# Merge-gate sigmoids moved to ScalarE's own function, with the top-k rounds and the background matmul fill rescheduled in the hybrid attention layer

A Trainium2 kernel in raw Bass, reviewed for correctness before it was run.

## The reference

~~~python
import jax, jax.numpy as jnp
from jax import lax
import numpy as np
D_MODEL = 1024
BATCH = 1
SEQ = 512
DEPTH = 1
HEAD_DIM = 64
DSA_HEADS = 8
DSA_LATENT = 128
IDX_HEADS = 8
IDX_DIM = 32
DSA_TOPK_MAX = 256
NSA_HEADS = 8
NSA_KV_HEADS = 2
NSA_GROUP = NSA_HEADS // NSA_KV_HEADS
CMP_LEN = 32
CMP_STRIDE = 16
CMP_HIDDEN = 128
SLC_LEN = 64
SLC_TOPN = 16
WINDOW = 512
FORCE_BONUS = 1e6
Q_BLOCK = 128
D_FF = 4 * D_MODEL
RMS_EPS = 1e-6
NEG_INF = -1e30
WIDTH_A = DSA_HEADS * HEAD_DIM
WIDTH_B = NSA_HEADS * HEAD_DIM
NSA_KV_W = NSA_KV_HEADS * HEAD_DIM
COL_SIZES = (WIDTH_A, DSA_LATENT, IDX_HEADS * IDX_DIM, IDX_DIM, IDX_HEADS,
             WIDTH_B, 6 * NSA_KV_W, 3 * NSA_HEADS, 2 * D_MODEL)
D_IN = WIDTH_A + DSA_LATENT + IDX_HEADS * IDX_DIM + IDX_DIM + IDX_HEADS + WIDTH_B + 6 * NSA_KV_W + 3 * NSA_HEADS + 2 * D_MODEL
kernel_name = "hybrid_dsa_nsa_gated_block"
def rms_norm(x, g):
    xf = x.astype(jnp.float32)
    y = xf * lax.rsqrt(jnp.mean(xf * xf, axis=-1, keepdims=True) + RMS_EPS)
    return (y * g.astype(jnp.float32)).astype(x.dtype)
def alibi_slopes(n_heads):
    return jnp.asarray(2.0 ** (-8.0 * np.arange(1, n_heads + 1) / n_heads), dtype=jnp.float32)
def masked_softmax(s, valid):
    p = jax.nn.softmax(jnp.where(valid, s, NEG_INF), axis=-1)
    return jnp.where(valid, p, 0.0)
def split_cols(a, sizes):
    out, start = [], 0
    for n in sizes:
        out.append(a[..., start:start + n])
        start += n
    return out
def to_blocks(a, nb):
    return a.reshape((a.shape[0], nb, Q_BLOCK) + a.shape[2:]).swapaxes(0, 1)
def from_blocks(a):
    a = a.swapaxes(0, 1)
    return a.reshape((a.shape[0], a.shape[1] * a.shape[2]) + a.shape[3:])
def dsa_mixer(q, c_kv, q_idx, k_idx, w_idx, g_q, g_k, g_lat, w_uk, w_uv):
    B, S = q.shape[0], q.shape[1]
    nb = S // Q_BLOCK
    topk = min(DSA_TOPK_MAX, S // 4)
    c = rms_norm(c_kv, g_lat)
    k = rms_norm(c @ w_uk, g_k)
    v = c @ w_uv
    q = rms_norm(q, g_q)
    w_idx = w_idx * (IDX_HEADS ** -0.5 * IDX_DIM ** -0.5)
    slopes = alibi_slopes(DSA_HEADS)
    bi = jnp.arange(B)[:, None, None]
    s_pos = jnp.arange(S)
    def block(args):
        qb, qib, wb, start = args
        t = start + jnp.arange(Q_BLOCK)
        logits = jnp.einsum('bthd,bsd->bths', qib, k_idx).astype(jnp.float32)
        score = jnp.einsum('bths,bth->bts', jax.nn.relu(logits), wb.astype(jnp.float32))
        score = jnp.where((s_pos[None, :] <= t[:, None])[None], score, -jnp.inf)
        _, idx = lax.top_k(score, topk)
        ks = k[bi, idx]
        vs = v[bi, idx]
        dist = (t[None, :, None] - idx).astype(jnp.float32)
        s = jnp.einsum('bthd,btkd->bthk', qb, ks).astype(jnp.float32) * (HEAD_DIM ** -0.5)
        s = s - slopes[None, None, :, None] * dist[:, :, None, :]
        p = masked_softmax(s, (dist >= 0)[:, :, None, :])
        return jnp.einsum('bthk,btkd->bthd', p.astype(vs.dtype), vs)
    starts = jnp.arange(nb, dtype=jnp.int32) * Q_BLOCK
    out = lax.map(block, (to_blocks(q, nb), to_blocks(q_idx, nb), to_blocks(w_idx, nb), starts))
    return from_blocks(out).reshape(B, S, WIDTH_A)
def nsa_mixer(q, kv, gates, g_q, g_kc, g_ks, g_kw, pe_cmp, phi_k1, phi_k2, phi_v1, phi_v2):
    B, S = q.shape[0], q.shape[1]
    KH, G, dh = NSA_KV_HEADS, NSA_GROUP, HEAD_DIM
    nb = S // Q_BLOCK
    scale = dh ** -0.5
    q = rms_norm(q.reshape(B, S, KH, G, dh), g_q)
    k_c, v_c, k_s, v_s, k_w, v_w = [a.reshape(B, S, KH, dh) for a in split_cols(kv, (NSA_KV_W,) * 6)]
    k_s = rms_norm(k_s, g_ks)
    k_w = rms_norm(k_w, g_kw)
    slopes = alibi_slopes(NSA_HEADS).reshape(KH, G)
    pos = jnp.arange(S)
    n_cmp = (S - CMP_LEN) // CMP_STRIDE + 1
    cmp_start = jnp.arange(n_cmp) * CMP_STRIDE
    blk_pos = cmp_start[:, None] + jnp.arange(CMP_LEN)[None, :]
    def compress(a, w1, w2):
        blocks = a[:, blk_pos] + pe_cmp[None, None, :, None, :]
        blocks = blocks.transpose(0, 1, 3, 2, 4).reshape(B, n_cmp, KH, CMP_LEN * dh)
        return jax.nn.gelu(blocks @ w1) @ w2
    kc = rms_norm(compress(k_c, phi_k1, phi_k2), g_kc)
    vc = compress(v_c, phi_v1, phi_v2)
    valid_c = (cmp_start + CMP_LEN - 1)[None, :] <= pos[:, None]
    s_c = jnp.einsum('bsgqd,bcgd->bsgqc', q, kc).astype(jnp.float32) * scale
    p_c = masked_softmax(s_c, valid_c[None, :, None, None, :])
    o_cmp = jnp.einsum('bsgqc,bcgd->bsgqd', p_c.astype(vc.dtype), vc)
    n_slc = S // SLC_LEN
    slc_start = jnp.arange(n_slc) * SLC_LEN
    overlap = ((cmp_start[:, None] < slc_start[None, :] + SLC_LEN)
               & (cmp_start[:, None] + CMP_LEN > slc_start[None, :])).astype(jnp.float32)
    imp = jnp.einsum('bsgqc,cj->bsgj', p_c, overlap)
    cur = pos // SLC_LEN
    blk = jnp.arange(n_slc)
    future = blk[None, :] > cur[:, None]
    forced = (blk[None, :] == 0) | (blk[None, :] == cur[:, None]) | (blk[None, :] == cur[:, None] - 1)
    imp = jnp.where(future[None, :, None, :], -jnp.inf,
                    imp + jnp.where(forced, FORCE_BONUS, 0.0)[None, :, None, :])
    n_top = min(SLC_TOPN, n_slc)
    _, sel = lax.top_k(imp, n_top)
    kb = k_s.reshape(B, n_slc, SLC_LEN, KH, dh).transpose(0, 3, 1, 2, 4)
    vb = v_s.reshape(B, n_slc, SLC_LEN, KH, dh).transpose(0, 3, 1, 2, 4)
    kw_pad = jnp.pad(k_w, ((0, 0), (WINDOW, 0), (0, 0), (0, 0)))
    vw_pad = jnp.pad(v_w, ((0, 0), (WINDOW, 0), (0, 0), (0, 0)))
    bi = jnp.arange(B)[:, None, None, None]
    gi = jnp.arange(KH)[None, None, :, None]
    win_len = WINDOW + Q_BLOCK
    def block(args):
        qb, selb, start = args
        t = start + jnp.arange(Q_BLOCK)
        ks = kb[bi, gi, selb]
        vs = vb[bi, gi, selb]
        kpos = selb[..., None] * SLC_LEN + jnp.arange(SLC_LEN)
        dist = (t[None, :, None, None, None] - kpos).astype(jnp.float32)
        s = jnp.einsum('btgqd,btgnld->btgqnl', qb, ks).astype(jnp.float32) * scale
        s = s - slopes[None, None, :, :, None, None] * dist[:, :, :, None]
        s = s.reshape(B, Q_BLOCK, KH, G, n_top * SLC_LEN)
        valid = (dist >= 0).reshape(B, Q_BLOCK, KH, 1, n_top * SLC_LEN)
        p = masked_softmax(s, valid).reshape(B, Q_BLOCK, KH, G, n_top, SLC_LEN)
        o_slc = jnp.einsum('btgqnl,btgnld->btgqd', p.astype(vs.dtype), vs)
        kw = lax.dynamic_slice_in_dim(kw_pad, start, win_len, axis=1)
        vw = lax.dynamic_slice_in_dim(vw_pad, start, win_len, axis=1)
        wpos = start - WINDOW + jnp.arange(win_len)
        wd = t[:, None] - wpos[None, :]
        wvalid = (wd >= 0) & (wd < WINDOW) & (wpos[None, :] >= 0)
        s_w = jnp.einsum('btgqd,bsgd->btgqs', qb, kw).astype(jnp.float32) * scale
        s_w = s_w - slopes[None, None, :, :, None] * wd.astype(jnp.float32)[None, :, None, None, :]
        p_w = masked_softmax(s_w, wvalid[None, :, None, None, :])
        o_win = jnp.einsum('btgqs,bsgd->btgqd', p_w.astype(vw.dtype), vw)
        return o_slc, o_win
    starts = jnp.arange(nb, dtype=jnp.int32) * Q_BLOCK
    o_slc, o_win = lax.map(block, (to_blocks(q, nb), to_blocks(sel, nb), starts))
    o_slc = from_blocks(o_slc)
    o_win = from_blocks(o_win)
    g = jax.nn.sigmoid(gates.reshape(B, S, KH, G, 3))
    o = g[..., 0:1] * o_cmp + g[..., 1:2] * o_slc + g[..., 2:3] * o_win
    return o.reshape(B, S, WIDTH_B)
def setup_inputs(seed: int = 0) -> dict:
    key = jax.random.key(seed)
    ks = jax.random.split(key, 24)
    f32 = jnp.float32
    L, dh = DEPTH, HEAD_DIM
    def nrm(k, shape, scale):
        return jax.random.normal(k, shape, f32) * scale
    def gain(k, n):
        return 1.0 + 0.05 * jax.random.normal(k, (DEPTH, n), f32)
    return {
        "x": nrm(ks[0], (BATCH, SEQ, D_MODEL), 1.0),
        "g_mix": gain(ks[1], D_MODEL),
        "w_in": nrm(ks[2], (L, D_MODEL, D_IN), D_MODEL ** -0.5),
        "g_q_a": gain(ks[3], dh),
        "g_k_a": gain(ks[4], dh),
        "g_lat_a": gain(ks[5], DSA_LATENT),
        "w_uk_a": nrm(ks[6], (L, DSA_LATENT, dh), DSA_LATENT ** -0.5),
        "w_uv_a": nrm(ks[7], (L, DSA_LATENT, dh), DSA_LATENT ** -0.5),
        "g_q_b": gain(ks[8], dh),
        "g_kc_b": gain(ks[9], dh),
        "g_ks_b": gain(ks[10], dh),
        "g_kw_b": gain(ks[11], dh),
        "pe_cmp_b": nrm(ks[12], (L, CMP_LEN, dh), 0.1),
        "phi_k1_b": nrm(ks[13], (L, CMP_LEN * dh, CMP_HIDDEN), (CMP_LEN * dh) ** -0.5),
        "phi_k2_b": nrm(ks[14], (L, CMP_HIDDEN, dh), CMP_HIDDEN ** -0.5),
        "phi_v1_b": nrm(ks[15], (L, CMP_LEN * dh, CMP_HIDDEN), (CMP_LEN * dh) ** -0.5),
        "phi_v2_b": nrm(ks[16], (L, CMP_HIDDEN, dh), CMP_HIDDEN ** -0.5),
        "w_up_a": nrm(ks[17], (L, WIDTH_A, D_MODEL), WIDTH_A ** -0.5),
        "w_up_b": nrm(ks[18], (L, WIDTH_B, D_MODEL), WIDTH_B ** -0.5),
        "w_out": nrm(ks[19], (L, D_MODEL, D_MODEL), D_MODEL ** -0.5),
        "g_mlp": gain(ks[20], D_MODEL),
        "w_ff1": nrm(ks[21], (L, D_MODEL, D_FF), D_MODEL ** -0.5),
        "w_ff2": nrm(ks[22], (L, D_FF, D_MODEL), D_FF ** -0.5),
    }
def reference(x, g_mix, w_in, g_q_a, g_k_a, g_lat_a, w_uk_a, w_uv_a, g_q_b, g_kc_b, g_ks_b, g_kw_b,
              pe_cmp_b, phi_k1_b, phi_k2_b, phi_v1_b, phi_v2_b, w_up_a, w_up_b, w_out, g_mlp, w_ff1, w_ff2):
    B, S = x.shape[0], x.shape[1]
    for l in range(DEPTH):
        h = rms_norm(x, g_mix[l])
        proj = h @ w_in[l]
        q_a, c_a, qi_a, ki_a, wi_a, q_b, kv_b, gate_b, gate_m = split_cols(proj, COL_SIZES)
        o_a = dsa_mixer(q_a.reshape(B, S, DSA_HEADS, HEAD_DIM), c_a,
                        qi_a.reshape(B, S, IDX_HEADS, IDX_DIM), ki_a, wi_a,
                        g_q_a[l], g_k_a[l], g_lat_a[l], w_uk_a[l], w_uv_a[l])
        o_b = nsa_mixer(q_b, kv_b, gate_b, g_q_b[l], g_kc_b[l], g_ks_b[l], g_kw_b[l],
                        pe_cmp_b[l], phi_k1_b[l], phi_k2_b[l], phi_v1_b[l], phi_v2_b[l])
        gate_a_m, gate_b_m = split_cols(gate_m, (D_MODEL, D_MODEL))
        merged = jax.nn.sigmoid(gate_a_m) * (o_a @ w_up_a[l]) + jax.nn.sigmoid(gate_b_m) * (o_b @ w_up_b[l])
        x = x + merged @ w_out[l]
        h2 = rms_norm(x, g_mlp[l])
        x = x + jnp.square(jax.nn.relu(h2 @ w_ff1[l])) @ w_ff2[l]
    return x
_drawn_inputs = setup_inputs
def setup_inputs(seed=0):
    import zlib
    import numpy as np
    out = dict(_drawn_inputs(seed))
    spreads = {}
    factors = {'g_q_a': 5.941,
     'g_k_a': 7.701,
     'g_lat_a': 3.301,
     'g_q_b': 8.0,
     'g_kc_b': 23.464,
     'g_ks_b': 8.0,
     'g_kw_b': 8.0,
     'pe_cmp_b': 3.113}
    for name, (base, spread) in spreads.items():
        noise = np.random.default_rng([zlib.crc32(name.encode()), seed]).standard_normal(out[name].shape)
        drawn = base * np.exp(spread * noise) if base else spread * noise
        out[name] = __import__('jax').numpy.asarray(drawn.astype(out[name].dtype))
    for name, factor in factors.items():
        out[name] = (out[name] * factor).astype(out[name].dtype)
    return out
~~~

## The kernel before

This version passed the check below.

Parts that the change does not touch are left out, as marked.

~~~python
from contextlib import ExitStack
import concourse.bass as bass
from concourse import mybir
F32 = mybir.dt.float32
F32R = mybir.dt.float32r
ALU = mybir.AluOpType
ACT = mybir.ActivationFunctionType
AX = mybir.AxisListType
P = 128
BANK = 512
SLC_LEN, SLC_TOPN, WINDOW, TOPK_MAX = 64, 16, 512, 256
CMP_LEN, CMP_STRIDE = 32, 16
EPS = 1e-6
MASKED = 1e33
FUTURE = -3.0e38
TAKEN = -3.4e38
FILL = ((2, 2, 2, 1), (2, 2, 2, 1), (1, 1, 1, 1), (2, 2, 2, 2))
TAIL = 6
GELU_IN, GELU_CUBE = 0.7978845608028654, 0.044715
class Banks:
    def __init__(self):
        self.uses = [0] * 8
        self.at = {}
    def use(self, key, bank):
        self.uses[bank] += 1
        self.at[key] = (bank, self.uses[bank])
    def __getitem__(self, key):
        return self.at[key]
def hybrid_layer(nc, x, g_mix, w_in, g_q_a, g_k_a, g_lat_a, w_uk_a, w_uv_a, g_q_b, g_kc_b, g_ks_b, g_kw_b,
                 pe_cmp_b, phi_k1_b, phi_k2_b, phi_v1_b, phi_v2_b, w_up_a, w_up_b, w_out, g_mlp, w_ff1, w_ff2,
                 out):
    _, S, D = x.shape
    DH = g_q_a.shape[1]
    LAT = g_lat_a.shape[1]
    WA, WB = w_up_a.shape[1], w_up_b.shape[1]
    H = WA // DH
    KH = 2
    G = H // KH
    IH, ID = 8, 32
    FF = w_ff1.shape[2]
    HID = phi_k1_b.shape[2]
    TT = S // P
    KT = D // P
    NCMP = (S - CMP_LEN) // CMP_STRIDE + 1
    CP = NCMP + 1
    TOPK = min(TOPK_MAX, S // 4)
    assert S == BANK and KT == 8 and TT == 4 and H == 8 and DH == 64 and LAT == P and HID == P and CP == 32
    assert min(SLC_TOPN, S // SLC_LEN) == S // SLC_LEN and WINDOW >= S and TOPK == P and WA == WB == 4 * P
    KVW = KH * DH
    Q_A = 0
    IDX = WA
    Q_B = IDX + LAT + IH * ID + ID + IH
    KV = Q_B + WB
    GATE_M = KV + 6 * KVW + 3 * H
    C_IDX, C_KV1, C_KV2, C_QB, C_QA = range(5)
    PROJ = [(IDX, Q_B - IDX), (KV, 3 * KVW), (KV + 3 * KVW, 3 * KVW + 3 * H), (Q_B, WB), (Q_A, WA)]
    def ktiles(w, n=None):
        return w.rearrange("(k p) n -> p k n", p=P)
    w_in_k, w_ff1_k, w_ff2_k = ktiles(w_in[0]), ktiles(w_ff1[0]), ktiles(w_ff2[0])
# ... lines 60 to 65 left out
    for m in (1, 0):
        for i in range(KT):
            if i % 2 == 0:
                c0 = GATE_M + m * D + i * P
                panels.append((w_in_k[:, :, c0:c0 + 2 * P], KT, 2 * P))
            tiles.append(("gate", m, i, len(panels) - 1, KT, i % 2 * P))
    for m in (1, 0):
        up_k = ktiles((w_up_a, w_up_b)[m][0])
        for i in range(KT):
            if i % 4 == 0:
                panels.append((up_k[:, :, i * P:(i + 4) * P], 4, BANK))
            tiles.append(("up", m, i, len(panels) - 1, 4, i % 4 * P))
    tile_at = {tile[:3]: t for t, tile in enumerate(tiles)}
    OUT0 = len(panels)
    for n in range(2):
        panels += [(w_out_k[:, 4 * hf:4 * hf + 4, n * BANK:(n + 1) * BANK], 4, BANK) for hf in range(2)]
    FF1 = len(panels)
    NFF1 = 2 * FF // BANK
    FF2 = FF1 + NFF1
    NFF2 = FF // P // 2
    assert FF1 % 2 == 0 and NFF1 % 4 == 0 and NFF2 % 2 == 0
    SLC, WIN, DSA = range(3)
    units = [(br, tt, h) for br in (SLC, WIN, DSA) for tt in range(TT) for h in range(H)]
    NU = len(units)
    T_LAG, PV_LAG = 2, 3
    script = []
    def step(*what):
        script.append(what)
    atoms = [(t, k) for t, tile in enumerate(tiles) for k in range(tile[4])]
    UP_A_ATOM = min(i for i, (t, _) in enumerate(atoms) if t == tile_at[("up", 0, 0)])
    next_atom = 0
    def fill(n, until=UP_A_ATOM):
        nonlocal next_atom
        for _ in range(min(n, until - next_atom)):
            t, k = atoms[next_atom]
            next_atom += 1
            step("tile", t, k)
            p = tiles[t][3]
            if k == tiles[t][4] - 1 and (t + 1 == len(tiles) or tiles[t + 1][3] != p):
                step("split", p + 2)
    rounds = [(tt, k) for tt in range(1, TT) for k in range(TOPK // 8)]
    late = {2 + 2 * tt: [("qaT", tt)] for tt in range(TT)}
    for tt in range(TT):
        s0 = (tt + 1) * H + PV_LAG + 1
        for i, kind in enumerate(("cmpS", "cmp_norm", "cmpPT", "cmpO")):
            late.setdefault(s0 + i, []).append((kind, tt))
        late.setdefault(2 * TT * H + PV_LAG + 2 + tt, []).append(("oT", 1, tt))
    for u in range(NU + PV_LAG):
        if u < NU:
            step("qk", u)
            if u >= 2 and rounds:
                step("topk", *rounds.pop(0))
        if 0 <= u - T_LAG < NU:
            step("pT", u - T_LAG)
        for what in late.pop(u, []):
            step(*what)
        fill(FILL[min(u // (TT * H), 3)][u // H % TT])
        if u >= PV_LAG:
            step("pv", u - PV_LAG)
            if u - PV_LAG == NU - 1:
                for tt in range(TT - 1):
                    step("oT", 0, tt)
            if u - PV_LAG == NU - 1 or u > PV_LAG and (u - PV_LAG) % H == 0:
                step("close", (u - PV_LAG) // H if u - PV_LAG == NU - 1 else (u - PV_LAG) // H - 1)
    assert not late and not rounds
    fill(TAIL)
    step("oT", 0, TT - 1)
    fill(len(atoms))
    fill(len(atoms), len(atoms))
    bank = Banks()
    bank.use("gains", 0)
    for tt in range(TT):
        for hf in range(2):
            bank.use(("hT", tt, hf), 2 * tt + hf)
    def use_set(prefix, s, count=4):
        for i in range(count):
            bank.use((*prefix, i), 4 * s + i % 4)
    use_set(("proj", C_IDX), 0)
    use_set(("proj", C_KV1), 1)
    use_set(("T_idx",), 0)
    use_set(("proj", C_KV2), 0)
    INDEX_UNITS = [(tt, h) for tt in range(1, TT) for h in range(IH)]
    use_set(("kv_a",), 1, 1)
    for i in range(4):
        bank.use(("cmpT", i), 4 + (1 + i) % 4)
    for g in range(KH):
        bank.use(("ksT", g), 4 + (5 + g) % 4)
    for u in range(len(INDEX_UNITS)):
        bank.use(("index", u), 4 + (7 + u) % 4)
    use_set(("proj", C_QB), 1)
    bank.use("kaT", 0)
    for g in range(KH):
        bank.use(("kwT", g), 1 + g)
    for t in range(2):
        bank.use(("hidden", t), (3 + t) % 4)
    use_set(("proj", C_QA), 0)
    for i in range(4):
        bank.use(("qbT", i), 4 + i)
    bank.use("kc", 4)
    bank.use("vc", 5)
    bank.use("kcT", 6)
    rings = {"O": (0, 1), "S": (2, 3), "PT": (4, 5), "tile": (6, 7)}
    turn = dict.fromkeys(rings, 0)
    def use_ring(ring, key):
        bank.use(key, rings[ring][turn[ring] % 2])
        turn[ring] += 1
    for kind, *a in script:
# ... lines 173 to 179 left out
        elif kind == "pT":
            use_ring("PT", ("PT", a[0]))
        elif kind == "pv" and a[0] % H == 0:
            use_ring("O", ("O", a[0] // H))
        elif kind == "tile" and a[1] == 0:
            use_ring("tile", ("tile", a[0]))
    for n in range(2):
        use_set(("out", n), n)
# ... lines 188 to 200 left out
    for c in range(5):
        halves += 1
        released[2 * c], released[2 * c + 1] = ("half", halves), ("full", ("proj", c, 3))
    for t, tile in enumerate(tiles):
        released[tile[3]] = ("full", ("tile", t))
    for n in range(2):
        halves += 1
        released[OUT0 + 2 * n], released[OUT0 + 2 * n + 1] = ("half", halves), ("full", ("out", n, 3))
    HALVES_FF1 = halves
    with ExitStack() as ctx:
        def sem(name):
            return ctx.enter_context(nc.semaphore(name))
        psum = ctx.enter_context(nc.psum_tensor("psum", [P, 8, BANK], F32))
# ... lines 214 to 219 left out
        K = 1024
# ... lines 221 to 234 left out
        R_GMIX, R_GMLP, R_LAT = 0, KT, 2 * KT
        R_QA, R_KA, R_QB, R_KS, R_KW, R_KC = range(2 * KT + 1, 2 * KT + 7)
        R_PE = 2 * KT + 7
        NG = R_PE + CMP_LEN // 2
# ... lines 239 to 250 left out
        NORMS = {}
# ... lines 252 to 276 left out
        Z = small + 4 * K
# ... lines 278 to 296 left out
        cT = place("cT", [P, S], Z + 89 * K)
        score_at = [None, 0, 2 * P, 5 * P]
        score = place("score", [P, 9 * P], Z + 95 * K)
        prob = place("prob", [P, 3, S], Z + 100 * K)
# ... lines 301 to 311 left out
        kc_dup = place("kc_dup", [CP * KH, 2, DH], Z + 38 * K + 512)
        merge = [[place(f"g{m}_{i}", [P, S], at) for i, at in enumerate(ats)] for m, ats in enumerate((
            [Z + k * K for k in (0, 2, 4, 6, 8, 10, 16, 18)],
            [Z + k * K for k in (20, 22, 57, 59, 61, 63)] + [small, small + 2 * K]))]
        oT_hi = [place(f"oT_hi{m}", [P, 4, S], Z + k * K, F32R) for m, k in enumerate((67, 24))]
        oT_lo = [place(f"oT_lo{m}", [P, 4, S], Z + k * K, F32R) for m, k in enumerate((48, 77))]
        mT_hi = place("mT_hi", [P, KT, S], Z + 32 * K, F32R)
        mT_lo = [place(f"mT_lo{i}", [P, S], Z + k * K, F32R) for i, k in enumerate((0, 2, 4, 6, 8, 10, 16, 18))]
        act = place("act", [P, FF // P, S], Z)
        a_hi = place("a_hi", [P, 2, 2 * S], Z + 64 * K, F32R)
        a_lo = place("a_lo", [P, 2, 2 * S], Z + 72 * K, F32R)
        assert base + Z + 112 * K <= nc.sbuf_usable_end
        bank_full = [sem(f"bank_full{b}") for b in range(8)]
        bank_drained = [sem(f"bank_drained{b}") for b in range(8)]
        stage_loaded = [sem(f"stage_loaded{i}") for i in range(2)]
        hi_done = sem("hi_done")
        split_done = sem("split_done")
        half_used = sem("half_used")
        ff2_used = sem("ff2_used")
        x_loaded = [sem(f"x_loaded{tt}") for tt in range(TT)]
        x_reloaded = sem("x_reloaded")
        gains_loaded = sem("gains_loaded")
        small_loaded = sem("small_loaded")
        phi1_loaded = sem("phi1_loaded")
        stored = sem("stored")
        consts = sem("consts")
        x_squared = sem("x_squared")
        x_var = sem("x_var")
        x_rstd = sem("x_rstd")
        x_scaled = sem("x_scaled")
        h_hi_done = sem("h_hi_done")
        h_lo_done = sem("h_lo_done")
        norm_squared = sem("norm_squared")
        norm_summed = sem("norm_summed")
        norm_rstd = sem("norm_rstd")
        ev_names = ["cn", "ki_dup", "cmp_dup", "ks_dup", "ka_dup", "kw_dup", "qb_n", "qa_n", "kc_dup", "gelu_in",
                    "tanh", "gelu", "gate_exp", "gate_b"]
        ev = {n: sem("ev_" + n) for n in ev_names}
        index_added = sem("index_added")
        score_masked = sem("score_masked")
        exp_done = sem("exp_done")
        pv_done = sem("pv_done")
        oT_hi_done = sem("oT_hi_done")
        mixed = sem("mixed")
        cmp_soft_in = sem("cmp_soft_in")
        cmp_exp = sem("cmp_exp")
        cmp_p = sem("cmp_p")
        m_hi_done = sem("m_hi_done")
        m_lo_done = sem("m_lo_done")
        relu_done = sem("relu_done")
        act_done = sem("act_done")
        a_hi_done = sem("a_hi_done")
        a_lo_done = sem("a_lo_done")
        y_done = sem("y_done")
        dve_chain = sem("dve_chain")
        pool_chain = sem("pool_chain")
        act_chain = sem("act_chain")
        def chained(eng, semaphore):
            count = [0]
            def link(ins):
                count[0] += 1
                ins.then_inc(semaphore, 1)
                eng.wait_ge(semaphore, count[0])
            return link
        def wait_full(eng, key):
            b, n = bank[key]
            eng.wait_ge(bank_full[b], n)
            return psum[:, b, :]
        def wait_drained(eng, key):
            b, n = bank[key]
            eng.wait_ge(bank_drained[b], n)
        def drained(ins, key):
            ins.then_inc(bank_drained[bank[key][0]], 1)
        def wait_released(eng, p):
            kind, what = released[p]
            if kind == "half":
                eng.wait_ge(half_used, what)
            else:
                wait_full(eng, what)
        def wait_pv(eng, u):
            if u % H == H - 1:
                wait_full(eng, ("O", u // H))
            else:
                eng.wait_ge(pv_done, u + 1 - u // H)
        SPLIT_SIZE = [k * n for _, k, n in panels] + [2048, 2048]
        def drains_probT(u):
            return "vector" if units[u][0] == DSA and u % 2 else "scalar"
        def round_oT(se, copy, m, tt):
            ps = wait_full(se, ("oT", m, tt))
            copy(oT_hi[m][:, :, tt * P:(tt + 1) * P], ps.rearrange("p (k t) -> p k t", k=4)).then_inc(oT_hi_done, 1)
        def weigh(ve, link, tt, ps, factor, key):
            o3 = ps.rearrange("p (h d) -> p h d", d=DH)
            link(nc.vector.tensor_tensor(o3, o3, factor[:, :, None].to_broadcast([P, H, DH]), ALU.mult))
            drained(nc.vector.tensor_tensor(o_b[:, tt, :], o_b[:, tt, :], ps, ALU.add), key)
            wait_drained(ve, key)
        def split_oT(ve, tt_op, m, tt):
            i = tt if m else TT + tt
            ps = wait_full(ve, ("oT", m, tt))
            ve.wait_ge(oT_hi_done, i + 1)
            tok = slice(tt * P, (tt + 1) * P)
            drained(tt_op(oT_lo[m][:, :, tok], ps.rearrange("p (k t) -> p k t", k=4),
                          oT_hi[m][:, :, tok].bitcast(F32), ALU.subtract), ("oT", m, tt))
        block = ctx.enter_context(nc.Block())
        @block.sync
        def _(sp):
            xv = x[0].rearrange("(t p) d -> p t d", p=P)
            for tt in range(TT):
                sp.dma_start(xt[:, tt, :], xv[:, tt, :]).then_inc(x_loaded[tt], 16)
                if tt == 0:
# ... lines 421 to 427 left out
                    for r, src in rows:
                        n = src.shape[0]
                        width = src.shape[1]
                        c0 = width if r in seen else 0
                        seen.add(r)
                        sp.dma_start(gain_rows[r:r + n, c0:c0 + width], src).then_inc(gains_loaded, 16)
            def load_panel(p):
# ... lines 435 to 530 left out
        CONSTS_ALL = 2 + 1 + 2 * H + 3 + 1
        @block.scalar
        def _(se):
            link = chained(se, act_chain)
            def copy(dst, src, scale=1.0):
                return nc.scalar.activation(dst, src, ACT.Copy, scale=scale)
            def round_panel(p):
# ... lines 538 to 540 left out
                n = SPLIT_SIZE[p]
                copy(w_hi[:, p % 2, 0:n], stage[:, p % 2, 0:n]).then_inc(hi_done, 1)
            def round_h(key, tt, hfl):
                i = 2 * tt + hfl
# ... lines 545 to 552 left out
            def drain_proj(c, dst):
                for tt in range(TT):
                    ps = wait_full(se, ("proj", c, tt))
                    drained(copy(dst[:, tt, :], ps[:, 0:PROJ[c][1]]), ("proj", c, tt))
            def drain_T(key, dst, gain=None):
                ps = wait_full(se, key)
                scale = 1.0 if gain is None else gains[:, gain:gain + 1]
# ... lines 560 to 575 left out
            ki = p_idx[:, :, LAT + IH * ID:LAT + IH * ID + ID]
            copy(ki_dup[:, :, :, :], ki[:, :, None, :].to_broadcast([P, TT, G, ID])).then_inc(ev["ki_dup"], 1)
            round_panel(3)
            round_panel(4)
# ... lines 580 to 593 left out
            def relu_unit(u):
# ... lines 595 to 597 left out
                if u >= 2:
                    se.wait_ge(index_added, u - 1)
                drained(nc.scalar.activation(relu[:, u % 2, 0:w], ps[:, 0:w], ACT.Relu), ("index", u))
            for u in range(len(INDEX_UNITS)):
                if u == 0:
# ... lines 603 to 609 left out
            squares("kw", p_kv2[:, :, KVW:2 * KVW], square[:, 0:TT * KVW].rearrange("p (t n) -> p t n", t=TT))
            nc.scalar.activation(gate_b[:, :, :], p_kv2[:, :, 3 * KVW:], ACT.Exp, scale=-1.0)\
                .then_inc(ev["gate_exp"], 1)
            round_panel(8)
# ... lines 614 to 616 left out
            se.wait_ge(ev["gelu_in"], 1)
            nc.scalar.activation(gel[:, :, :, :], gel[:, :, :, :], ACT.Tanh, scale=GELU_IN).then_inc(ev["tanh"], 1)
            round_panel(9)
            drain_proj(C_QB, p_q)
# ... lines 621 to 632 left out
                wait_drained(se, ("proj", C_QA, tt))
            squares("qa", pq, square[:, :])
            drain_T("kcT", kcT[:, :], R_KC)
            def drain_tok(key, dst, tt, gain=None):
                n = dst.shape[1]
                ps = wait_full(se, key)[:, 0:n * P].rearrange("p (k t) -> p k t", k=n)
                scale = 1.0 if gain is None else gains[:, gain:gain + 1]
                drained(copy(dst[:, :, tt * P:(tt + 1) * P], ps, scale), key)
            for kind, *a in script:
                if kind == "qk":
                    s, = a
                    w = (units[s][1] + 1) * P
                    wait_drained(se, ("S", s))
                    nc.scalar.activation(prob[:, s % 3, 0:w], prob[:, s % 3, 0:w], ACT.Exp, scale=-1.0,
                                         bias=neg_max[:, s % 4:s % 4 + 1],
                                         accum_out=row_sum[:, s:s + 1]).then_inc(exp_done, 1)
                elif kind == "pT" and drains_probT(a[0]) == "scalar":
                    u, = a
                    w = (units[u][1] + 1) * P
                    ps = wait_full(se, ("PT", u))
                    if u >= 2:
                        wait_pv(se, u - 2)
                    drained(copy(probT[:, u % 2, 0:w], ps[:, 0:w]), ("PT", u))
                elif kind == "qaT":
                    drain_tok(("qaT", a[0]), qaT, a[0], R_QA)
                elif kind == "cmpS":
                    tt, = a
                    se.wait_ge(cmp_soft_in, tt + 1)
                    nc.scalar.activation(cmp_e[:, tt, :, :], cmp_e[:, tt, :, :], ACT.Exp).then_inc(cmp_exp, 1)
                elif kind == "cmpPT":
                    drain_tok(("cmpPT", a[0]), cmp_pT, a[0])
                elif kind == "oT":
                    round_oT(se, copy, *a)
                elif kind == "split":
                    round_panel(a[0])
                elif kind == "tile":
                    t, k = a
                    what, m, i, _, nk, _ = tiles[t]
                    if k == nk - 1 and what == "gate":
                        ps = wait_full(se, ("tile", t))
                        drained(nc.scalar.activation(merge[m][i][:, :], ps, ACT.Exp, scale=-1.0), ("tile", t))
                    elif k == nk - 1 and m == 0:
                        se.wait_ge(mixed, i + 1)
                        copy(mT_hi[:, i, :], merge[0][i][:, :]).then_inc(m_hi_done, 1)
            for p in range(OUT0, FF1 - 1):
                round_panel(p + 2)
            for tt in range(TT):
                wait_drained(se, ("out", 1, tt))
                nc.scalar.activation(xs[:, tt, :], xt[:, tt, :], ACT.Square,
                                     accum_out=xss[:, TT + tt:TT + tt + 1]).then_inc(x_squared, 1)
                if tt >= 1:
                    for hfl in range(2):
                        round_h("h2T", tt - 1, hfl)
            for hfl in range(2):
                round_h("h2T", TT - 1, hfl)
            round_panel(FF1 + 1)
            with se.Fori(0, NFF1 // 4) as i:
                for k in range(4):
                    b0 = 4 * (k // 2)
                    if k % 2 == 0:
                        se.wait_ge(half_used, 2 * i + (HALVES_FF1 + 1 + k // 2))
                    else:
                        se.wait_ge(bank_full[b0 + 3], i + ff1_first[b0 + 3])
                    se.wait_ge(stage_loaded[k % 2], 32 * i + 16 * ((FF1 + 2 + k) // 2 + 1))
                    copy(w_hi[:, k % 2, :], stage[:, k % 2, :]).then_inc(hi_done, 1)
                    if k % 2:
                        for j in range(4):
                            nc.scalar.activation(act[:, bass.ds(8 * i + (b0 + j), 1), :].rearrange("p a t -> p (a t)"),
                                                 psum[:, b0 + j, :], ACT.Relu).then_inc(bank_drained[b0 + j], 1)
            def round_act(q, pair, count):
                se.wait_ge(act_done, count)
                copy(a_hi[:, q % 2, :], act[:, pair, :].rearrange("p a t -> p (a t)")).then_inc(a_hi_done, 1)
            for q in range(2):
                round_act(q, slice(2 * q, 2 * q + 2), FF // P)
            with se.Fori(0, NFF2 // 2 - 1) as i:
                for k in range(2):
                    se.wait_ge(ff2_used, 2 * i + (k + 1))
                    se.wait_ge(stage_loaded[k], 16 * i + 16 * ((FF2 + 2 + k) // 2 + 1))
                    copy(w_hi[:, k, :], stage[:, k, :]).then_inc(hi_done, 1)
                    copy(a_hi[:, k, :], act[:, bass.ds(4 * i + (4 + 2 * k), 2), :].rearrange("p a t -> p (a t)"))\
                        .then_inc(a_hi_done, 1)
        @block.vector
        def _(ve):
# ... lines 716 to 722 left out
            def scale_x(i, tt):
                ve.wait_ge(x_squared, i + 1)
                nc.vector.tensor_scalar(xvar[:, i:i + 1], xss[:, i:i + 1], 1.0 / D, EPS, ALU.mult, ALU.add)\
                    .then_inc(x_var, 1)
                ve.wait_ge(x_rstd, i + 1)
                nc.vector.tensor_scalar(xs[:, tt, :], xt[:, tt, :], xrstd[:, i:i + 1], None, ALU.mult)\
                    .then_inc(x_scaled, 1)
            def drain_h(i, tt, key, row):
                for hfl in range(2):
# ... lines 732 to 734 left out
                    if j >= 2:
                        ve.wait_ge(h_lo_done, j - 1)
                    drained(tt_op(hf[:, j % 2, :].rearrange("p (k t) -> p k t", k=4), ps.rearrange("p (k t) -> p k t", k=4),
                                  g[:, :, None].to_broadcast([P, 4, P]), ALU.mult), (key, tt, hfl))
                for hfl in range(2):
                    j = i + hfl
                    ve.wait_ge(h_hi_done, j + 1)
                    tok = slice(tt * P, (tt + 1) * P)
                    tt_op(hT_lo[:, 4 * hfl:4 * hfl + 4, tok],
                          hf[:, j % 2, :].rearrange("p (k t) -> p k t", k=4),
                          hT_hi[:, 4 * hfl:4 * hfl + 4, tok].bitcast(F32), ALU.subtract).then_inc(h_lo_done, 1)
            def norm(name, n, count, src=None):
                i, cols = NORMS[name]
                rows = CP * KH if name == "kc" else P
                ve.wait_ge(norm_squared, i)
                link(nc.vector.tensor_reduce(nss[0:rows, cols],
                                             square[0:rows, 0:count * n].rearrange("p (a n) -> p a n", n=n),
                                             AX.X, ALU.add))
                nc.vector.tensor_scalar(nvar[0:rows, cols], nss[0:rows, cols], 1.0 / n, EPS, ALU.mult, ALU.add)\
                    .then_inc(norm_summed, 1)
# ... lines 755 to 771 left out
            c = p_idx[:, :, 0:LAT]
            tt_op(c, c, r[:, :, None].to_broadcast([P, TT, LAT]), ALU.mult).then_inc(ev["cn"], 1)
            link(nc.vector.tensor_scalar(wi[:, :, :], p_idx[:, :, LAT + IH * ID + ID:],
                                         float(IH ** -0.5 * ID ** -0.5), None, ALU.mult))
# ... lines 776 to 820 left out
            link(nc.vector.tensor_scalar(gate_b[:, :, :], gate_b[:, :, :], 1.0, None, ALU.add))
            nc.vector.reciprocal(gate_b[:, :, :], gate_b[:, :, :]).then_inc(ev["gate_b"], 1)
            split_panel(8)
            for t in range(2):
# ... lines 825 to 835 left out
            tt_op(gel_v[:, :, :, 0:NCMP], gel[:, 1, :, None, :].to_broadcast([P, KH, G, NCMP]),
                  hid[:, 1, :, None, :].to_broadcast([P, KH, G, NCMP]), ALU.mult).then_inc(ev["gelu"], 1)
            split_panel(9)
            def scale_q(name):
# ... lines 840 to 842 left out
                q3 = p_q[:, :, :].rearrange("p t (h d) -> p (t h) d", d=DH)
                tt_op(q3, q3, r[:, :, None].to_broadcast([P, TT * H, DH]), ALU.mult).then_inc(ev[name + "_n"], 1)
            scale_q("qb")
            split_panel(10)
# ... lines 847 to 866 left out
            def split_merged(i):
                ve.wait_ge(m_hi_done, i + 1)
                tt_op(mT_lo[i][:, :], merge[0][i][:, :], mT_hi[:, i, :].bitcast(F32), ALU.subtract).then_inc(m_lo_done, 1)
            gates = gate_b[:, :, :].rearrange("p t (h b) -> p t h b", b=3)
            cs3 = cmp_sum[:, :].rearrange("p (t h) -> p t h", h=H)
            ve.wait_ge(score_masked, TT - 1)
            ve.wait_ge(ev["gate_b"], 1)
            for kind, *a in script:
                if kind == "qk":
# ... lines 876 to 879 left out
                    if s >= 3:
                        wait_full(ve, ("PT", s - 3))
                    if br == DSA and tt:
                        d = score[:, score_at[tt]:score_at[tt] + w]
                    else:
                        d = dist[:, S - w:S]
                    drained(nc.vector.tensor_tensor_reduce(out=prob[:, s % 3, 0:w], in0=ps[:, 0:w], in1=d,
                                                           scale=float(2.0 ** -(h + 1)), scalar=3e38, op0=ALU.add,
                                                           op1=ALU.min, accum_out=neg_max[:, s % 4:s % 4 + 1]),
                            ("S", s))
                elif kind == "topk":
# ... lines 891 to 894 left out
                    link(nc.vector.match_replace(sc, top8[:, :], sc, TAKEN))
                    if k == TOPK // 8 - 1:
                        link(nc.vector.tensor_scalar(sc, sc, TAKEN, MASKED, ALU.not_equal, ALU.mult))
                        link(tt_op(sc, sc, dist[:, S - w:S], ALU.add))
                elif kind == "pT" and drains_probT(a[0]) == "vector":
                    u, = a
                    w = (units[u][1] + 1) * P
                    ps = wait_full(ve, ("PT", u))
                    wait_pv(ve, u - 2)
                    drained(nc.vector.tensor_copy(probT[:, u % 2, 0:w], ps[:, 0:w]), ("PT", u))
                elif kind == "cmpS":
                    tt, = a
                    e = cmp_e[:, tt, :, :]
                    for par in range(2):
                        ps = wait_full(ve, ("cmpS", tt, par))
                        drained(tt_op(e[:, par:H:2, :], ps[:, 0:H // 2 * CP].rearrange("p (h c) -> p h c", c=CP),
                                      cmp_scale[:, :].rearrange("p (h c) -> p h c", c=CP)[:, par:H:2, :], ALU.mult),
                                ("cmpS", tt, par))
                        wait_drained(ve, ("cmpS", tt, par))
                    link(tt_op(e, e, cmp_mask[:, tt, None, :].to_broadcast([P, H, CP]), ALU.add))
                    m = cmp_max[:, tt * H:(tt + 1) * H]
                    link(nc.vector.tensor_reduce(m, e, AX.X, ALU.max))
                    tt_op(e, e, m[:, :, None].to_broadcast([P, H, CP]), ALU.subtract).then_inc(cmp_soft_in, 1)
                elif kind == "cmp_norm":
                    tt, = a
                    e = cmp_e[:, tt, :, :]
                    ve.wait_ge(cmp_exp, tt + 1)
                    cs = cs3[:, tt, :]
                    link(nc.vector.tensor_reduce(cs, e, AX.X, ALU.add))
                    link(nc.vector.reciprocal(cs, cs))
                    link(tt_op(cs, cs, gates[:, tt, :, 0], ALU.mult))
                    tt_op(e, e, cmp_valid[:, tt, None, :].to_broadcast([P, H, CP]), ALU.mult).then_inc(cmp_p, 1)
                elif kind == "cmpO":
                    weigh(ve, link, a[0], wait_full(ve, ("cmpO", a[0])), cs3[:, a[0], :], ("cmpO", a[0]))
                elif kind == "close":
                    ti, = a
                    br, tt, _ = units[ti * H]
                    ps = wait_full(ve, ("O", ti))
                    ve.wait_ge(exp_done, (ti + 1) * H)
                    inv = row_inv[:, ti * H:(ti + 1) * H]
                    link(nc.vector.reciprocal(inv, row_sum[:, ti * H:(ti + 1) * H]))
                    if br != DSA:
                        link(tt_op(inv, inv, gates[:, tt, :, 1 + br], ALU.mult))
                    if br == WIN:
                        weigh(ve, link, tt, ps, inv, ("O", ti))
                    else:
                        o = o_a if br == DSA else o_b
                        drained(tt_op(o[:, tt, :].rearrange("p (h d) -> p h d", d=DH),
                                      ps.rearrange("p (h d) -> p h d", d=DH),
                                      inv[:, :, None].to_broadcast([P, H, DH]), ALU.mult), ("O", ti))
                        wait_drained(ve, ("O", ti))
                elif kind == "oT":
                    split_oT(ve, tt_op, *a)
                elif kind == "split":
                    split_panel(a[0])
                elif kind == "tile":
                    t, k = a
                    what, m, i, _, nk, _ = tiles[t]
                    gi = merge[m][i][:, :]
                    if k < nk - 1:
                        pass
                    elif what == "gate":
                        wait_drained(ve, ("tile", t))
                        link(nc.vector.tensor_scalar(gi, gi, 1.0, None, ALU.add))
                        link(nc.vector.reciprocal(gi, gi))
                    else:
                        ps = wait_full(ve, ("tile", t))
                        drained(tt_op(gi, gi, ps, ALU.mult), ("tile", t))
                        wait_drained(ve, ("tile", t))
                        if m == 0:
                            tt_op(gi, gi, merge[1][i][:, :], ALU.add).then_inc(mixed, 1)
                            if i:
                                split_merged(i - 1)
            split_merged(KT - 1)
            split_panel(OUT0 + 2)
            split_panel(OUT0 + 3)
            ve.wait_ge(x_reloaded, 16)
            def add_residual(n, tt):
                ps = wait_full(ve, ("out", n, tt))
                dst = xt[:, tt, n * BANK:(n + 1) * BANK]
                drained(tt_op(dst, dst, ps, ALU.add), ("out", n, tt))
                wait_drained(ve, ("out", n, tt))
            for tt in range(TT):
                add_residual(0, tt)
            split_panel(FF1)
            for tt in range(TT):
                add_residual(1, tt)
                scale_x(TT + tt, tt)
                if tt >= 1:
                    drain_h(2 * TT + 2 * (tt - 1), tt - 1, "h2T", R_GMLP)
            drain_h(4 * TT - 2, TT - 1, "h2T", R_GMLP)
            split_panel(FF1 + 1)
            with ve.Fori(0, NFF1 // 4) as i:
                for k in range(4):
                    b0 = 4 * (k // 2)
                    ve.wait_ge(hi_done, 4 * i + (FF1 + 2 + k + 1))
                    tt_op(w_lo[:, k % 2, :], stage[:, k % 2, :], w_hi[:, k % 2, :].bitcast(F32), ALU.subtract)\
                        .then_inc(split_done, 1)
                    if k % 2:
                        for j in range(4):
                            a = act[:, bass.ds(8 * i + (b0 + j), 1), :].rearrange("p a t -> p (a t)")
# ... lines 996 to 1011 left out
            for tt in range(TT):
                for n in range(2):
                    ps = wait_full(ve, ("y", 2 * tt + n))
                    dst = xt[:, tt, n * BANK:(n + 1) * BANK]
                    tt_op(dst, dst, ps, ALU.add).then_inc(y_done, 1)
        @block.tensor
        def _(te):
# ... lines 1019 to 1030 left out
            def natural_panel(p, keys, lhs_hi, lhs_lo, half):
                n = panels[p][2]
                te.wait_ge(split_done, p + 1)
                for tt in range(TT):
                    dst = (open_bank(keys[tt]) if half == 0 else psum[:, bank[keys[tt]][0], :])[:, 0:n]
                    tok = slice(tt * P, (tt + 1) * P)
                    for k in range(4):
                        cols = slice(k * n, (k + 1) * n)
                        last = product(dst, lhs_hi[4 * half + k][:, tok], lhs_lo[4 * half + k][:, tok],
                                       w_hi[:, p % 2, cols], w_lo[:, p % 2, cols],
                                       start=half == 0 and k == 0, stop=half == 1 and k == 3)
                    if half:
                        full(last, keys[tt])
# ... lines 1044 to 1142 left out
            for kind, *a in script:
# ... lines 1144 to 1200 left out
                elif kind == "oT":
                    m, tt = a
                    wait_drained(te, ("O", 2 * TT + tt if m == 0 else TT + tt))
                    transposes(("oT", m, tt), [(o_b if m else o_a)[:, tt, k * P:(k + 1) * P] for k in range(4)])
                elif kind == "tile":
# ... lines 1206 to 1271 left out
_INS = ['x', 'g_mix', 'w_in', 'g_q_a', 'g_k_a', 'g_lat_a', 'w_uk_a', 'w_uv_a', 'g_q_b', 'g_kc_b', 'g_ks_b',
        'g_kw_b', 'pe_cmp_b', 'phi_k1_b', 'phi_k2_b', 'phi_v1_b', 'phi_v2_b', 'w_up_a', 'w_up_b', 'w_out', 'g_mlp',
        'w_ff1', 'w_ff2']
def kernel(**inputs):
# ... lines 1276 to 1280 left out
    for name in _INS:
        a = np.ascontiguousarray(inputs[name])
        arrays[f"in_{name}"] = a
        args.append(nc.dram_tensor(f"in_{name}", a.shape, mybir.dt.from_np(a.dtype), kind="ExternalInput").ap())
    out = nc.dram_tensor("out_x", inputs["x"].shape, mybir.dt.float32, kind="ExternalOutput").ap()
# ... lines 1286 to 1289 left out
~~~

## The change

The merge gates were formed as Exp on ScalarE followed by an add and a reciprocal on VectorE. The change drains the gate tiles as plain copies and applies `ACT.Sigmoid` to them in two batches, one per mixer, so VectorE loses two passes per gate tile and table switches stay few. Top-k rounds now run widest block first, in the units whose scores are narrow. The fill table is rebalanced so that TensorE has gate and up-projection work during the busy stretches and during the first sigmoid batch.

~~~diff
--- before.py
+++ after.py
@@ -13,9 +13,9 @@
 EPS = 1e-6
 MASKED = 1e33
 FUTURE = -3.0e38
 TAKEN = -3.4e38
-FILL = ((2, 2, 2, 1), (2, 2, 2, 1), (1, 1, 1, 1), (2, 2, 2, 2))
+FILL = ((2, 2, 2, 2), (2, 2, 2, 1), (1, 1, 1, 0), (2, 2, 2, 2))
 TAIL = 6
 GELU_IN, GELU_CUBE = 0.7978845608028654, 0.044715
 class Banks:
     def __init__(self):
@@ -102,9 +102,10 @@
             step("tile", t, k)
             p = tiles[t][3]
             if k == tiles[t][4] - 1 and (t + 1 == len(tiles) or tiles[t + 1][3] != p):
                 step("split", p + 2)
-    rounds = [(tt, k) for tt in range(1, TT) for k in range(TOPK // 8)]
+    SIGMOID_B = 2 * TT * H + 2
+    rounds = [(tt, k) for tt in range(TT - 1, 0, -1) for k in range(TOPK // 8)]
     late = {2 + 2 * tt: [("qaT", tt)] for tt in range(TT)}
     for tt in range(TT):
         s0 = (tt + 1) * H + PV_LAG + 1
         for i, kind in enumerate(("cmpS", "cmp_norm", "cmpPT", "cmpO")):
@@ -112,14 +113,17 @@
         late.setdefault(2 * TT * H + PV_LAG + 2 + tt, []).append(("oT", 1, tt))
     for u in range(NU + PV_LAG):
         if u < NU:
             step("qk", u)
-            if u >= 2 and rounds:
+            if rounds and u // H % TT < TT - 1:
                 step("topk", *rounds.pop(0))
         if 0 <= u - T_LAG < NU:
             step("pT", u - T_LAG)
         for what in late.pop(u, []):
             step(*what)
+        if u == SIGMOID_B:
+            step("sigmoid", 1)
+            fill(8)
         fill(FILL[min(u // (TT * H), 3)][u // H % TT])
         if u >= PV_LAG:
             step("pv", u - PV_LAG)
             if u - PV_LAG == NU - 1:
@@ -129,8 +133,9 @@
                 step("close", (u - PV_LAG) // H if u - PV_LAG == NU - 1 else (u - PV_LAG) // H - 1)
     assert not late and not rounds
     fill(TAIL)
     step("oT", 0, TT - 1)
+    step("sigmoid", 0)
     fill(len(atoms))
     fill(len(atoms), len(atoms))
     bank = Banks()
     bank.use("gains", 0)
@@ -351,8 +356,9 @@
         score_masked = sem("score_masked")
         exp_done = sem("exp_done")
         pv_done = sem("pv_done")
         oT_hi_done = sem("oT_hi_done")
+        sigmoids = sem("sigmoids")
         mixed = sem("mixed")
         cmp_soft_in = sem("cmp_soft_in")
         cmp_exp = sem("cmp_exp")
         cmp_p = sem("cmp_p")
@@ -662,16 +668,23 @@
                 elif kind == "cmpPT":
                     drain_tok(("cmpPT", a[0]), cmp_pT, a[0])
                 elif kind == "oT":
                     round_oT(se, copy, *a)
+                elif kind == "sigmoid":
+                    m, = a
+                    for i in range(KT):
+                        t = tile_at[("gate", m, i)]
+                        wait_drained(se, ("tile", t))
+                        gi = merge[m][i][:, :]
+                        nc.scalar.activation(gi, gi, ACT.Sigmoid).then_inc(sigmoids, 1)
                 elif kind == "split":
                     round_panel(a[0])
                 elif kind == "tile":
                     t, k = a
                     what, m, i, _, nk, _ = tiles[t]
                     if k == nk - 1 and what == "gate":
                         ps = wait_full(se, ("tile", t))
-                        drained(nc.scalar.activation(merge[m][i][:, :], ps, ACT.Exp, scale=-1.0), ("tile", t))
+                        drained(copy(merge[m][i][:, :], ps), ("tile", t))
                     elif k == nk - 1 and m == 0:
                         se.wait_ge(mixed, i + 1)
                         copy(mT_hi[:, i, :], merge[0][i][:, :]).then_inc(m_hi_done, 1)
             for p in range(OUT0, FF1 - 1):
@@ -950,16 +963,11 @@
                 elif kind == "tile":
                     t, k = a
                     what, m, i, _, nk, _ = tiles[t]
                     gi = merge[m][i][:, :]
-                    if k < nk - 1:
-                        pass
-                    elif what == "gate":
-                        wait_drained(ve, ("tile", t))
-                        link(nc.vector.tensor_scalar(gi, gi, 1.0, None, ALU.add))
-                        link(nc.vector.reciprocal(gi, gi))
-                    else:
+                    if k == nk - 1 and what == "up":
                         ps = wait_full(ve, ("tile", t))
+                        ve.wait_ge(sigmoids, i + 1 if m else KT + i + 1)
                         drained(tt_op(gi, gi, ps, ALU.mult), ("tile", t))
                         wait_drained(ve, ("tile", t))
                         if m == 0:
                             tt_op(gi, gi, merge[1][i][:, :], ALU.add).then_inc(mixed, 1)
~~~

## The check

The check is the build for the chip, then a run in the instruction-level simulator with its race detector on. The run must end, and the outputs must be finite and agree with the reference within bounds. The ways it can end:

A. it passes
B. a data race: two accesses to the same memory (SBUF, PSUM or DRAM) that nothing orders, a PSUM bank conflict among them
C. a semaphore race: a wait that different increments can meet, or an increment or clear that is not ordered with a wait and can change what the wait sees
D. deadlock or hang: instructions wait on each other for ever, whether the build finds the cycle, the simulator stops, or the run times out
E. NaN or inf turns up in an output or on the way
F. wrong values: finite, but they differ from the reference by more than the check allows
G. a read of memory that was never written or still holds another tile's data, or an access out of bounds
H. the build refuses the kernel: no space, an operand or instruction that the hardware rules do not allow, or a check of the builder such as low-precision accumulation
I. the chip stops the program with an error

## The review, before the run

**Fill schedule (least trusted).** `script` is one list walked by TensorE, ScalarE and VectorE, so a step's position fixes program order on TensorE too. With TT=4, H=8, KT=8 the atoms are:
- 0–63: gate m=1
- 64–127: gate m=0
- 128–159: up m=1
- 160–191: up m=0

Before the change, units 0–31 issue 8·(2+2+2+1)=56 atoms and units 32–63 another 56, giving 112. One per unit follows, so atom 128, the first up m=1 matmul, lands at u=80.

After the change, units 0–31 issue 64 and units 32–63 issue 56, giving 120. Units 64 and 65 bring 122. At u=66 `step("sigmoid", 1)` is followed by `fill(8)`, which issues atoms 122–129. Atoms 128 and 129 therefore belong to tile ("up", 1, 0), at u=66. The ordinary fill of 1 then issues atom 130.

An up tile yields `merge[m][i]`, shaped `[P, S]`, with all 512 tokens on the free axis. It needs `oT_hi[1]` and `oT_lo[1]` for all four token blocks. Those come from the `("oT", 1, tt)` steps at `2 * TT * H + PV_LAG + 2 + tt`, which is u=69 to 72 and is unchanged. Each is a TensorE transpose, a ScalarE rounding and a VectorE subtraction.

The attention output is not complete either. The last WIN `pv` (unit 63) comes after the fills within u=66, and `close` 7 comes at u=67. `fill` guards only the second up projection, through `until=UP_A_ATOM`=160. Nothing holds atom 128 behind the oT steps.

TensorE's tile body is not shown, but it must order its reads of `oT_hi` and `oT_lo` after ScalarE and VectorE wrote them. The natural form is a wait on the drain of `("oT", 1, tt)`. At u=66 that wait precedes the same engine's transposes, which alone lead to the drain. TensorE would stop there for ever, and ScalarE and VectorE would then stop on banks that never become full. If the old order was only implied by bank reuse, the matmul would read stale bytes.

**Sigmoid counts.** ScalarE increments `sigmoids` 8 times for m=1, then 8 for m=0. VectorE waits `i + 1 if m else KT + i + 1`, at most 16. There is one incrementer in order, so this is safe.

**Sigmoid inputs.** `wait_drained(se, ("tile", t))` covers ScalarE's own copy. Gate m=1 finishes at u=31, before the batch at u=66. Gate m=0 finishes at u=66, before the last batch. VectorE touches `gi` only after the sigmoid, so the in-place update is ordered.

**Second batch.** By the end of the loop 158 atoms are issued, and `fill(TAIL)` brings 160. `oT` 0 and `sigmoid` 0 then precede every up m=0 atom. Safe.

**Top-k.** There are 48 rounds. Units 0–23 and 32–55 satisfy `u // H % TT < TT - 1`, which is enough for all 48, so `assert not late and not rounds` holds. The last round is at u=55, and DSA first needs tt=1 at u=72. VectorE waits `score_masked` ≥ 3 before the script, so starting with tt=3 is safe.

**Weight panels.** A `split` still follows the end of panel p for p+2, and the bank ring still turns in tile order. Safe.

**Merge buffer reuse.** `merge[0][0]` is now written at u=35 instead of 39, ahead of the cmp steps for tt=3 at u=36–39. `merge[0][7]` is written at u=66 instead of 79. The old occupants of those bytes are among the omitted placements, so this is a smaller open doubt.

**Numerics.** Sigmoid replaces 1/(1+exp(−x)) directly. The skill page on ScalarE activation tables says a table switch costs time, not correctness, when loads are placed. No concern.

Chances: A 5%, B 3%, C 1%, D 79%, E 1%, F 8%, G 2%, H 1%, I 0%.

Forecast: D.

## The result

The version deadlocked.

~~~text
DeadlockException: Deadlock detected!
simulate(): machine quiescent with 13 timeline(s) still parked — deadlock:
  core 0 I-1056: parked on DeviceAcquire { device: Engine { engine: Activation, component: WAIT_STAGE }, role: OTHER, parts: DeviceParts { mask: 65535, mode: 0 } }
  core 0 I-1056: parked on SemWait { wait: SyncWait { sync_type: semaphore, id: 111, ant_name: Some("bank_drained3"), wait_mode: sem_ge_imm, wait_value: Some(50), wait_reg: None }, receive_overhead_ns: 8 }
  core 0 I-1058: parked on DeviceAcquire { device: Engine { engine: Activation, component: WAIT_STAGE }, role: OTHER, parts: DeviceParts { mask: 65535, mode: 0 } }
  core 0 I-1060: parked on DeviceAcquire { device: Engine { engine: Activation, component: WAIT_STAGE }, role: OTHER, parts: DeviceParts { mask: 65535, mode: 0 } }
  core 0 I-224: parked on SemWait { wait: SyncWait { sync_type: semaphore, id: 119, ant_name: Some("split_done"), wait_mode: sem_ge_imm, wait_value: Some(21), wait_reg: None }, receive_overhead_ns: 0 }
  core 0 I-2262: parked on SemWait { wait: SyncWait { sync_type: semaphore, id: 103, ant_name: Some("bank_full3"), wait_mode: sem_ge_imm, wait_value: Some(50), wait_reg: None }, receive_overhead_ns: 11 }
  core 0 I-386: parked on SemWait { wait: SyncWait { sync_type: semaphore, id: 133, ant_name: Some("x_var"), wait_mode: sem_ge_imm, wait_value: Some(5), wait_reg: None }, receive_overhead_ns: 35 }
  core 0 I-388: parked on DeviceAcquire { device: Engine { engine: Pool, component: WAIT_STAGE }, role: OTHER, parts: DeviceParts { mask: 65535, mode: 0 } }
  core 0 I-390: parked on DeviceAcquire { device: Engine { engine: Pool, component: WAIT_STAGE }, role: OTHER, parts: DeviceParts { mask: 65535, mode: 0 } }
  core 0 I-392: parked on DeviceAcquire { device: Engine { engine: Pool, component: WAIT_STAGE }, role: OTHER, parts: DeviceParts { mask: 65535, mode: 0 } }
  core 0 I-4861: parked on SemWait { wait: SyncWait { sync_type: semaphore, id: 110, ant_name: Some("bank_drained2"), wait_mode: sem_ge_imm, wait_value: Some(52), wait_reg: None }, receive_overhead_ns: 12 }
  core 0 I-6319: parked on DeviceAcquire { device: Engine { engine: Pool, component: WAIT_STAGE }, role: OTHER, parts: DeviceParts { mask: 65535, mode: 0 } }
  Core 0: DVE waits for PE, PE waits for ACT, ACT waits for DVE.
  The program has branches, so an instruction said to be still to come may never run.
[cut]
~~~

## The repair

A later version passed the same check. Against the failing version:

~~~diff
--- before.py
+++ after.py
@@ -8,19 +8,19 @@
 AX = mybir.AxisListType
 P = 128
 BANK = 512
 SLC_LEN, SLC_TOPN, WINDOW, TOPK_MAX = 64, 16, 512, 256
 CMP_LEN, CMP_STRIDE = 32, 16
 EPS = 1e-6
 MASKED = 1e33
 FUTURE = -3.0e38
 TAKEN = -3.4e38
-FILL = ((2, 2, 2, 2), (2, 2, 2, 1), (1, 1, 1, 0), (2, 2, 2, 2))
+FILL = ((2, 2, 2, 1), (2, 2, 2, 1), (1, 1, 1, 0), (2, 2, 2, 2))
 TAIL = 6
 GELU_IN, GELU_CUBE = 0.7978845608028654, 0.044715
 class Banks:
     def __init__(self):
         self.uses = [0] * 8
         self.at = {}
     def use(self, key, bank):
         self.uses[bank] += 1
         self.at[key] = (bank, self.uses[bank])
~~~

## Why

The script is one list that TensorE, ScalarE and VectorE each walk, so a step's place in it is also its place in TensorE's program. The failing version puts the first m=1 up-projection atom ahead of the transposes whose results it needs.

**The arithmetic.** Atoms 0–63 are gate m=1, 64–127 are gate m=0, and 128 opens tile ("up", 1, 0).
- `FILL = ((2, 2, 2, 2), (2, 2, 2, 1), ...` issues 64 atoms in units 0–31 and 56 in units 32–63, which is 120. Units 64 and 65 bring 122.
- At u=66, `fill(8)` issues atoms 122–129, so atom 128 falls at u=66.
- The `("oT", 1, tt)` steps stand at `2 * TT * H + PV_LAG + 2 + tt`, which is u=69 to 72.

Only the second up-projection is held back, by `until=UP_A_ATOM`.

**The tool's message.** Before the rings start, banks 2 and 3 have six uses each. Suppose qaT, cmpS (two keys per tt), cmpPT, cmpO and oT all take the S ring. The lines that assign them are left out, so this is an inference, but the numbers fit. The 20 extra uses all come by u=39.
- ("S", 67) is then turn 87, bank 3, use 50.
- ("S", 66) and ("S", 68) are bank 2, uses 50 and 51.
- ("oT", 1, 0) is turn 90, bank 2, use 52.

In code order, TensorE comes first to the up tile at u=66, then to qk 67, then to the transpose of ("oT", 1, 0) at u=69. By this count it parks at the up tile on `bank_drained2` ≥ 52, which is the drain of ("oT", 1, 0), a use that it has still to fill itself.

VectorE has reached qk 67 and parks on `bank_full3` ≥ 50. ScalarE has reached `wait_drained(se, ("S", s))` for s=67 and parks on `bank_drained3` ≥ 50, which VectorE would give. ScalarE is thus past the sigmoid batch at u=66.

The waits on `split_done` ≥ 21 and `x_var` ≥ 5 fit as downstream. The last split step before the stall is panel 19, and `x_var` reaches 5 only in the second `scale_x` round.

**The repair.** Its only line sets `FILL[0][3]` from 2 back to 1, which takes out eight atoms. The count is 112 after u=63 and 114 after u=65, and `fill(8)` then issues atoms 114–121 at u=66. One atom per unit follows, so atom 128 falls at u=72. There `for what in late.pop(u, [])` emits ("oT", 1, 3) before `fill`.

The up tile now stands just after the last transpose it needs. This removes the cycle and does not merely silence the check. It adds no guard, however: one more atom before u=72 would put atom 128 ahead of a transpose again.

By the same count, neither addition does it alone. The repaired version keeps `fill(8)` and passes. The denser `FILL` without `fill(8)` would also put atom 128 at u=72 (not run). Only the two together bring it to u=66.

The `sigmoids` counts, the reversed top-k order, the copy drains and the zero in the third row of `FILL` stay in the passing version and are not the cause.

**Not settled.** The tool's summary says "PE waits for ACT". In the code shown the drain of oT is VectorE's, in `split_oT`, after ScalarE's `oT_hi_done`. Why the summary names ACT is not shown; it does warn that an instruction still to come may never run. TensorE's tile body is left out, so its wait is known from the message only. Whether the earlier gate m=0 writes into `merge` were safe at the failing pace is not shown either.

## On a chip

It would hang on a chip too, though no run on a chip is shown. TensorE waits for a drain that only its own later transposes can bring about, and the Trainium skill's page "Debugging Trainium Hangs" names unsatisfiable semaphore waits as a cause of kernel hangs. The PE queue's reordering would not help, since by the skill's TensorE page it only pulls weight loads ahead and keeps matmuls in program order.

## The review in hindsight

The review was right in letter and cause. The step that decided it was counting atoms across the phases: "Atoms 128 and 129 therefore belong to tile ("up", 1, 0), at u=66", set against the oT steps at u=69 to 72 and the note that `fill` guards only the second up projection. It then placed the wait and the transposes in one engine's order, as "that wait precedes the same engine's transposes".

TensorE's tile body was not available, so it kept a branch for stale reads. The message, `bank_drained2` at 52, points by the count under Why to an explicit wait. Its counts for the sigmoids, the top-k rounds and the tail agree with the code. One detail is off: the review had ScalarE stop on a bank that never becomes full, but by the count it parked on a drain that VectorE owes. The bank uses before and inside the rings could have been counted to predict the parked values, but part of that assignment is left out.

## What to carry to other kernels

When a static schedule is made denser, recount the position of the first consumer of each late product, and place it against the steps that make that product on the same in-order engine. Two fill increases that are each harmless by the count can together pull a consumer ahead of its producer. A limit that guards one consumer, as `until=UP_A_ATOM` does here, says nothing about its twin. In the deadlock report, turn the awaited bank count back into a key: a wait for a use that the waiting engine has still to fill shows the cycle.
